# A change to a kernel

A Trainium2 kernel in Tile. Each change is traced through the code before it is run; then its result is given, and at the end why.

## The inputs

From the reference program:

~~~python
D_MODEL = 1024
BATCH = 1
SEQ = 512
DEPTH = 2
ROPE_BASE = 10000.0
NORM_EPS = 1e-6
MLA_HEADS = D_MODEL // 128
MLA_QK_NOPE = 128
MLA_QK_ROPE = 64
MLA_V_DIM = 128
MLA_Q_LORA = 3 * D_MODEL // 8
MLA_KV_LORA = D_MODEL // 8
ATTN_Q_BLOCK = 128
POOL_WINDOWS = (2, 4, 8, 16)
POOL_GROUPS = len(POOL_WINDOWS)
POOL_GROUP_DIM = D_MODEL // POOL_GROUPS
MIX_A = MLA_HEADS * MLA_V_DIM
MIX_B = POOL_GROUPS * POOL_GROUP_DIM
EVEN_MIX = MIX_A + MIX_B
EVEN_SPLITS = (MLA_Q_LORA, MLA_Q_LORA + MLA_KV_LORA, MLA_Q_LORA + MLA_KV_LORA + MLA_QK_ROPE,
               MLA_Q_LORA + MLA_KV_LORA + MLA_QK_ROPE + MIX_B)
EVEN_IN = EVEN_SPLITS[-1] + EVEN_MIX
RET_HEADS = D_MODEL // 256
RET_DK = 256
RET_DV = 512
RET_CHUNK = 128
RET_QK = RET_HEADS * RET_DK
RET_V = RET_HEADS * RET_DV
ODD_IN = 2 * RET_QK + 2 * RET_V
N_EVEN = (DEPTH + 1) // 2
N_ODD = DEPTH // 2
kernel_name = 'hybrid_mla_pool_retention_encoder'
_drawn_inputs = setup_inputs
def setup_inputs(seed: int = 0) -> dict:
    key = jax.random.key(seed)
    ks = jax.random.split(key, 24)
    f32 = jnp.float32
    nrm = lambda k, shape, scale: jax.random.normal(k, shape, f32) * scale
    gain = lambda k, shape: 1.0 + 0.05 * jax.random.normal(k, shape, f32)
    x = jax.random.normal(ks[0], (BATCH, SEQ, D_MODEL), f32)
    positions = (jnp.arange(SEQ, dtype=jnp.int32)[None, :]
                 + jax.random.randint(ks[1], (BATCH, 1), 0, 4096, dtype=jnp.int32))
    base_decay = jnp.log(2.0 ** (5.0 + jnp.arange(RET_HEADS, dtype=f32)) - 1.0)
    return {
        'x': x,
        'positions': positions,
        'a_norm_g': gain(ks[2], (N_EVEN, D_MODEL)),
        'a_w_in': nrm(ks[3], (N_EVEN, D_MODEL, EVEN_IN), D_MODEL ** -0.5),
        'a_q_norm_g': gain(ks[4], (N_EVEN, MLA_Q_LORA)),
        'a_w_uq': nrm(ks[5], (N_EVEN, MLA_Q_LORA, MLA_HEADS * (MLA_QK_NOPE + MLA_QK_ROPE)), MLA_Q_LORA ** -0.5),
        'a_kv_norm_g': gain(ks[6], (N_EVEN, MLA_KV_LORA)),
        'a_w_ukv': nrm(ks[7], (N_EVEN, MLA_KV_LORA, MLA_HEADS * (MLA_QK_NOPE + MLA_V_DIM)), MLA_KV_LORA ** -0.5),
        'a_pool_w': nrm(ks[8], (N_EVEN, POOL_GROUPS, POOL_GROUP_DIM, POOL_GROUP_DIM), POOL_GROUP_DIM ** -0.5),
        'a_pool_scale': 1.0 + 0.1 * jax.random.normal(ks[9], (N_EVEN, MIX_B), f32),
        'a_w_out': nrm(ks[10], (N_EVEN, EVEN_MIX, D_MODEL), EVEN_MIX ** -0.5),
        'r_norm_g': gain(ks[11], (N_ODD, D_MODEL)),
        'r_w_in': nrm(ks[12], (N_ODD, D_MODEL, ODD_IN), D_MODEL ** -0.5),
        'r_decay_fwd': base_decay[None, :] + 0.1 * jax.random.normal(ks[13], (N_ODD, RET_HEADS), f32),
        'r_decay_bwd': base_decay[None, :] + 0.1 * jax.random.normal(ks[14], (N_ODD, RET_HEADS), f32),
        'r_gn_g': gain(ks[15], (N_ODD, RET_V)),
        'r_w_out': nrm(ks[16], (N_ODD, RET_V, D_MODEL), RET_V ** -0.5),
        'final_norm_g': gain(ks[17], (D_MODEL,)),
    }
def setup_inputs(seed=0):
    import zlib
    import numpy as np
    out = dict(_drawn_inputs(seed))
    spreads = {}
    factors = {'a_q_norm_g': 8.0,
     'a_kv_norm_g': 8.0,
     'a_pool_scale': 5.135,
     'r_norm_g': 3.182,
     'r_gn_g': 6.355}
    for name, (base, spread) in spreads.items():
        noise = np.random.default_rng([zlib.crc32(name.encode()), seed]).standard_normal(out[name].shape)
        drawn = base * np.exp(spread * noise) if base else spread * noise
        out[name] = __import__('jax').numpy.asarray(drawn.astype(out[name].dtype))
    for name, factor in factors.items():
        out[name] = (out[name] * factor).astype(out[name].dtype)
    return out
~~~

## The kernel

This version passes the check below.

~~~python
import math
from contextlib import ExitStack
import numpy as np
import concourse.bass as bass
import concourse.tile as tile
from concourse import mybir
from concourse._compat import with_exitstack
from concourse.masks import make_identity
F32 = mybir.dt.float32
F32R = mybir.dt.float32r
I32 = mybir.dt.int32
I16 = mybir.dt.int16
AF = mybir.ActivationFunctionType
ALU = mybir.AluOpType
AX = mybir.AxisListType
P = 128
T = 512
DM = 1024
EPS = 1e-6
TWO_PI = 2.0 * math.pi
INV_2PI = 1.0 / TWO_PI
PIECES = (6.28125, 0.0019378662109375, -2.562999725341797e-06, 3.968374073792802e-09)
RND = 12582912.0
PI_LO = 3.1415925
WINDOWS = (2, 4, 8, 16)
PAD = 16
QN, KVN, PSC, RN, GN = 0, 3, 4, 12, 20
NVEC = 36
@with_exitstack
def trunk(ctx: ExitStack, tc: tile.TileContext, x, positions, a_norm_g, a_w_in, a_q_norm_g, a_w_uq,
          a_kv_norm_g, a_w_ukv, a_pool_w, a_pool_scale, a_w_out, r_norm_g, r_w_in, r_decay_fwd,
          r_decay_bwd, r_gn_g, r_w_out, final_norm_g, freqs, edges, out):
    nc = tc.nc
    sb = ctx.enter_context(tc.tile_pool(name="sb", bufs=1))
    ps = ctx.enter_context(tc.tile_pool(name="ps", bufs=1, space=bass.MemoryType.PSUM))
    count = [0]
    BUFS = {"hT": 16, "xT": 8, "y": 8, "V": 8, "qk": 8, "pt": 8, "t": 8, "l1": 13,
            "raw": 3, "wH": 3, "wL": 3, "sm": 24}
    PBUFS = {"mm": 4, "sc": 2, "tr": 2}
    def S(tag, shape=(P, T), dt=F32):
        count[0] += 1
        return sb.tile(list(shape), dt, tag=tag, name=f"{tag}_{count[0]}", bufs=BUFS[tag])
    def C(name, shape, dt=F32):
        return sb.tile(list(shape), dt, tag=name, name=name, bufs=1)
    def PS(tag):
        count[0] += 1
        return ps.tile([P, T], F32, tag=tag, name=f"{tag}_{count[0]}", bufs=PBUFS[tag])
    mm = nc.tensor.matmul
    act = nc.scalar.activation
    V = nc.vector
    G = nc.gpsimd
    pin = tc.keep_in_program_order
    def f(ap):
        return ap.bitcast(F32)
    def mm3(pt, lH, lL, rH, rL, st, sp, pin=False):
        i = mm(pt, lhsT=lH, rhs=rH, start=st, stop=False)
        if pin:
            tc.keep_in_program_order(i)
        mm(pt, lhsT=lH, rhs=rL, start=False, stop=False)
        mm(pt, lhsT=lL, rhs=rH, start=False, stop=sp)
    def split(src, tag):
        h = S(tag, dt=F32R)
        l = S(tag, dt=F32R)
        nc.scalar.copy(h, src)
        V.tensor_sub(l, src, f(h))
        return h, l
    def wunit(src, *dims):
        return wsplit(*wload(src, *dims))
    def wload(src, *dims):
        n = int(np.prod(dims))
        names = "abc"[:len(dims)]
        pat = f"p ({' '.join(names)}) -> p {' '.join(names)}"
        kw = dict(zip(names, dims))
        raw = S("raw", (P, 1024))
        rv = raw[:, :n].rearrange(pat, **kw) if len(dims) > 1 else raw[:, :n]
        if isinstance(src, list):
            for i, one in enumerate(src):
                nc.sync.dma_start(rv[:, :, i], one)
        else:
            nc.sync.dma_start(rv, src)
        return raw, n, pat, kw, len(dims)
    def wsplit(raw, n, pat, kw, nd, cuts=1, then=lambda i: i):
        h = S("wH", (P, 1024), F32R)
        l = S("wL", (P, 1024), F32R)
        for i in range(cuts):
            c = slice(i * n // cuts, (i + 1) * n // cuts)
            then(nc.scalar.copy(h[:, c], raw[:, c]))
            then(V.tensor_sub(l[:, c], raw[:, c], f(h[:, c])))
        if nd > 1:
            return h[:, :n].rearrange(pat, **kw), l[:, :n].rearrange(pat, **kw)
        return h[:, :n], l[:, :n]
    w_in = a_w_in[0]
    vrow0 = S("t")[:8, :P]
    nc.scalar.dma_start(vrow0, a_norm_g.rearrange("o (k p) -> (o k) p", p=P))
    xt = [[None] * 4 for _ in range(4)]
    def load_x(q):
        for i in range(2):
            v = S("l1").rearrange("p (t n) -> p t n", t=2)
            nc.sync.dma_start(v, x[0, i * 256:(i + 1) * 256, q * 256:(q + 1) * 256]
                              .rearrange("(t p) n -> p t n", p=P))
            xt[2 * i][q] = v[:, 0]
            xt[2 * i + 1][q] = v[:, 1]
    def w_cols(w, c0):
        return wunit(w[:, c0:c0 + P].rearrange("(k p) n -> p k n", p=P), 8, P)
    raws = []
    def load_pair(q):
        load_x(q)
        raws.append(wload(w_in[q * 256:(q + 1) * 256, 0:384].rearrange("(k p) n -> p k n", p=P), 2, 384))
    for q in range(3):
        load_pair(q)
    zero = S("t", dt=F32R)
    G.memset(f(zero), 0.0)
    warm = PS("sc")
    for i in range(6):
        mm(warm, lhsT=zero[:, 0:P], rhs=zero, start=True, stop=True)
    ident = C("ident", (P, P))
    make_identity(nc, ident)
    ones = C("ones", (P, P), F32R)
    G.memset(f(ones), 1.0)
    mhalf = C("mhalf", (P, 4))
    G.memset(mhalf, -0.5)
    vps = PS("tr")
    nc.tensor.transpose(vps[:, :8], vrow0, ident[:8, :8])
    cols0 = C("cols0", (P, 8))
    pin(V.tensor_copy(cols0, vps[:, :8]))
    cols = C("cols", (P, NVEC))
    def col(i):
        return cols[:, i:i + 1]
    def pow_mhalf(sums, scale):
        v = S("sm", (P, 4))
        V.tensor_scalar(out=v, in0=sums, scalar1=scale, scalar2=EPS, op0=ALU.mult, op1=ALU.add)
        r = S("sm", (P, 4))
        G.tensor_tensor(out=r, in0=v, in1=mhalf, op=ALU.pow)
        return r
    def token_sums(sq):
        h, l = split(sq, "t")
        pt = PS("tr")
        tc.keep_in_program_order(mm(pt, lhsT=ones, rhs=h, start=True, stop=False))
        mm(pt, lhsT=ones, rhs=l, start=False, stop=True)
        sums = S("sm", (P, 4))
        junk = S("t")
        for t in range(4):
            tk = slice(t * P, (t + 1) * P)
            V.scalar_tensor_tensor(out=junk[:, tk], in0=pt[:, tk], scalar=1.0, in1=ident, op0=ALU.mult,
                                   op1=ALU.mult, accum_out=sums[:, t:t + 1])
        return sums
    def bcast(r, scale=1.0):
        if scale != 1.0:
            rs = S("sm", (P, 4))
            V.tensor_scalar(out=rs, in0=r, scalar1=scale, scalar2=1.0, op0=ALU.mult, op1=ALU.mult)
            r = rs
        rh = S("sm", (P, 4), F32R)
        V.tensor_copy(rh, r)
        rl = S("sm", (P, 4))
        V.tensor_sub(rl, r, f(rh))
        dh = S("t", dt=F32R)
        dl = S("t", dt=F32R)
        for t in range(4):
            tk = slice(t * P, (t + 1) * P)
            V.tensor_scalar(out=dh[:, tk], in0=ident, scalar1=f(rh)[:, t:t + 1], scalar2=1.0,
                            op0=ALU.mult, op1=ALU.mult)
            act(dl[:, tk], ident, AF.Copy, scale=rl[:, t:t + 1])
        pt = PS("tr")
        tc.keep_in_program_order(mm(pt, lhsT=ones, rhs=dh, start=True, stop=False))
        mm(pt, lhsT=ones, rhs=dl, start=False, stop=True)
        return pt
    later = []
    def tick(n):
        for _ in range(min(n, len(later))):
            later.pop(0)()
    def tables(ci, sgn, tag, work):
        r, k, kh, c, s = S(work), S(work), S(work), S(tag), S(tag)
        def ts(out, a, s1, s2, o0, o1):
            later.append(lambda: V.tensor_scalar(out=out, in0=a, scalar1=s1, scalar2=s2, op0=o0, op1=o1))
        def stt(out, a, sc, b, o1=ALU.add):
            later.append(lambda: V.scalar_tensor_tensor(out=out, in0=a, scalar=sc, in1=b, op0=ALU.mult, op1=o1))
        later.append(lambda: pin(V.tensor_scalar(out=r, in0=posf, scalar1=fq[:, ci:ci + 1], scalar2=1.0,
                                                 op0=ALU.mult, op1=ALU.mult)))
        ts(k, r, INV_2PI, RND, ALU.mult, ALU.add)
        ts(k, k, RND, 1.0, ALU.subtract, ALU.mult)
        ts(kh, k, 1.0 / 4096.0, RND, ALU.mult, ALU.add)
        ts(kh, kh, RND, 4096.0, ALU.subtract, ALU.mult)
        stt(k, kh, -1.0, k)
        for part in (kh, k):
            for pc in PIECES[:3]:
                stt(r, part, -pc, r)
        stt(k, kh, 1.0, k)
        stt(r, k, -PIECES[3], r)
        ts(k, r, INV_2PI, RND, ALU.mult, ALU.add)
        ts(k, k, RND, 1.0, ALU.subtract, ALU.mult)
        for pc in PIECES:
            stt(r, k, -pc, r)
        ts(r, r, PI_LO, -PI_LO, ALU.min, ALU.max)
        later.append(lambda: act(s, r, AF.Sin, scale=sgn))
        stt(k, r, -1.0, r, ALU.min)
        later.append(lambda: act(c, k, AF.Sin, bias=fq[:, 3:4]))
        return c, s
    hH, hL, xT = [], [], []
    held = [PS("mm") for _ in range(3)]
    def x_pair(q):
        pts = []
        for k in (2 * q, 2 * q + 1):
            pt = PS(("tr", "tr", "sc", "sc")[k % 4])
            for t in range(4):
                nc.tensor.transpose(pt[:, t * P:(t + 1) * P], xt[t][q][:, (k % 2) * P:(k % 2 + 1) * P], ident)
            h = S("hT", dt=F32R)
            l = S("hT", dt=F32R)
            pin(act(h, pt, AF.Copy, scale=cols0[:, k:k + 1]))
            pin(V.scalar_tensor_tensor(out=l, in0=pt, scalar=cols0[:, k:k + 1], in1=f(h), op0=ALU.mult,
                                       op1=ALU.subtract))
            hH.append(h)
            hL.append(l)
            pts.append(pt)
        u = wsplit(*raws[q], cuts=2, then=pin)
        xT.extend([S("xT"), S("xT")])
        pin(nc.scalar.copy(xT[-2], pts[0]))
        pin(V.tensor_copy(xT[-1], pts[1]))
        return u
    us = [x_pair(0)]
    load_pair(3)
    fq = C("fq", (P, 4))
    nc.sync.dma_start(fq, freqs)
    posf = C("posf", (P, T))
    posi = S("V", dt=I32)
    nc.sync.dma_start(posi, positions[0].partition_broadcast(P))
    for q in range(4):
        if q < 3:
            us.append(x_pair(q + 1))
        uH, uL = us[q]
        for k in (2 * q, 2 * q + 1):
            for m in range(3):
                ms = slice(m * P, (m + 1) * P)
                mm3(held[m], uH[:, k % 2, ms], uL[:, k % 2, ms], hH[k], hL[k], k == 0, k == 7)
    pin(V.tensor_copy(posf, posi))
    vrow = S("t")[:NVEC, :P]
    for src, at, n in ((a_q_norm_g, QN, 3), (a_kv_norm_g, KVN, 1),
                       (a_pool_scale, PSC, 8), (r_norm_g, RN, 8), (r_gn_g, GN, 16)):
        nc.sync.dma_start(vrow[at:at + n, :], src.rearrange("o (k p) -> (o k) p", p=P))
    edge = C("edge", (P, 64))
    nc.sync.dma_start(edge, edges.partition_broadcast(P))
    dec = C("dec", (P, 8))
    nc.sync.dma_start(dec[:, 0:4], r_decay_fwd[0].partition_broadcast(P))
    nc.sync.dma_start(dec[:, 4:8], r_decay_bwd[0].partition_broadcast(P))
    vps = PS("tr")
    nc.tensor.transpose(vps[:, :NVEC], vrow, ident[:NVEC, :NVEC])
    V.tensor_copy(cols, vps[:, :NVEC])
    def gemm_T(w, c0, nm, evac, hH, hL):
        for m in range(nm):
            uH, uL = w_cols(w, c0 + m * P)
            pt = PS("mm")
            for k in range(8):
                mm3(pt, uH[:, k], uL[:, k], hH[k], hL[k], k == 0, k == 7)
            evac(m, pt)
            tick(2)
    cq = []
    def keep_R(m, pt):
        c = S("y")
        V.tensor_mul(c, pt, R)
        cq.append(c)
    ssq = C("ssq", (P, 16))
    for q in range(4):
        for t in range(4):
            junk = S("t")
            act(junk[:, 0:256], xt[t][q], AF.Square, accum_out=ssq[:, 4 * t + q:4 * t + q + 1])
    ss = S("sm", (P, 4))
    V.tensor_reduce(out=ss, in_=ssq.rearrange("p (t q) -> p t q", q=4), axis=AX.X, op=ALU.add)
    R = C("R", (P, T))
    rp = bcast(pow_mhalf(ss, 1.0 / DM))
    nc.scalar.copy(R, rp)
    for m in range(3):
        keep_R(m, held[m])
    gemm_T(w_in, 384, 1, keep_R, hH, hL)
    raw = S("raw", (P, 1024))
    r3 = raw[:, 0:512].rearrange("p (k n) -> p k n", k=8)
    nc.sync.dma_start(r3, w_in[:, 512:576].rearrange("(k p) n -> p k n", p=P))
    u = S("wH", (P, 1024), F32R)
    u3 = u.rearrange("p (k n) -> p k n", k=8)
    nc.scalar.copy(u3[:, :, 0:64], r3)
    V.tensor_sub(u3[:, :, 64:128], r3, f(u3[:, :, 0:64]))
    krp = PS("mm")
    for k in range(8):
        mm(krp, lhsT=u3[:, k], rhs=hH[k], start=k == 0, stop=False)
        mm(krp, lhsT=u3[:, k], rhs=hL[k], start=False, stop=k == 7)
    def rope_rows(pt, c, s):
        raw = S("t")
        sw = S("t")
        t1 = S("t")
        nc.scalar.copy(raw, pt)
        for b in range(4):
            o = b ^ 1
            nc.sync.dma_start(sw[b * 32:(b + 1) * 32], raw[o * 32:(o + 1) * 32])
        V.tensor_mul(t1, raw, c)
        V.tensor_mul(sw, sw, s)
        V.tensor_add(t1, t1, sw)
        return t1
    kr = S("y")
    low = S("t")
    nc.scalar.copy(low[0:64], krp[64:128])
    V.tensor_add(low[0:64], krp[0:64], low[0:64])
    V.tensor_mul(kr[0:64], low[0:64], R[0:64])
    nc.scalar.copy(kr[64:128], kr[0:64])
    def norm_T(cs, n, gcol, scale):
        sq = S("t")
        act(sq, cs[0], AF.Square)
        for c in cs[1:]:
            s2 = S("t")
            act(s2, c, AF.Square)
            V.tensor_add(sq, sq, s2)
        yield
        r = pow_mhalf(token_sums(sq), 1.0 / n)
        yield
        rb = bcast(r, scale)
        H, L = [], []
        for i, c in enumerate(cs):
            t = S("t")
            V.scalar_tensor_tensor(out=t, in0=c, scalar=col(gcol + i), in1=rb, op0=ALU.mult, op1=ALU.mult)
            h, l = split(t, "l1")
            H.append(h)
            L.append(l)
        yield H, L
    GATE = 1600
    gp = C("gp", (P, 2, T))
    def gate_in(mt):
        def ev(m, pt):
            V.tensor_mul(gp[:, mt % 2], pt, R)
        gemm_T(w_in, GATE + mt * P, 1, ev, hH, hL)
    def gate_pair():
        act(gp, gp, AF.Silu)
    POOL = 576
    W = T + 2 * PAD
    plu = {}
    def pool_in(gi):
        w = WINDOWS[gi]
        left = w // 2
        right = w - 1 - left
        dd = []
        def pool_ev(m, pt):
            u = S("pt", (P, W))
            G.memset(u[:, 0:PAD], 0.0)
            G.memset(u[:, PAD + T:], 0.0)
            V.tensor_mul(u[:, PAD:PAD + T], pt, R)
            cur, n, step = u, W, 1
            while step < w:
                nx = S("pt", (P, W))
                n -= step
                V.tensor_add(nx[:, 0:n], cur[:, 0:n], cur[:, step:step + n])
                cur = nx
                step *= 2
            at = PAD - left
            V.tensor_mul(cur[:, at:at + left], cur[:, at:at + left], edge[:, gi * 16:gi * 16 + left])
            if right:
                V.tensor_mul(cur[:, at + T - right:at + T], cur[:, at + T - right:at + T],
                             edge[:, gi * 16 + 8:gi * 16 + 8 + right])
            d = S("t")
            V.scalar_tensor_tensor(out=d, in0=cur[:, at:at + T], scalar=1.0 / w, in1=u[:, PAD:PAD + T],
                                   op0=ALU.mult, op1=ALU.subtract)
            dd.append(split(d, "qk"))
        gemm_T(w_in, POOL + gi * 256, 2, pool_ev, hH, hL)
        if gi % 2 == 0:
            plu[0] = wunit(a_pool_w[0, gi:gi + 2].rearrange("g (k p) n -> p (g k) n", p=P), 4, 256)
        return dd
    def pool_out(gi, dd, ytag, gated=False):
        plus = plu[0]
        res = []
        if not gated:
            gate_in(8 + gi * 2)
            gate_in(9 + gi * 2)
        gate_pair()
        for m in range(2):
            pt = PS("mm")
            for k in range(2):
                ms = slice(m * P, (m + 1) * P)
                mm3(pt, plus[0][:, (gi % 2) * 2 + k, ms], plus[1][:, (gi % 2) * 2 + k, ms],
                    dd[k][0], dd[k][1], k == 0, k == 1)
            y = S("t")
            V.scalar_tensor_tensor(out=y, in0=pt, scalar=col(PSC + gi * 2 + m), in1=gp[:, m],
                                   op0=ALU.mult, op1=ALU.mult)
            res.append(split(y, ytag))
        return res
    norms = [norm_T(cq[0:3], 384, QN, 192.0 ** -0.5), norm_T(cq[3:4], 128, KVN, 1.0)]
    for n in norms:
        next(n)
    dd = pool_in(0)
    for n in norms:
        next(n)
    gate_in(8)
    (qnH, qnL), (kvH, kvL) = [next(n) for n in norms]
    kvH, kvL = kvH[0], kvL[0]
    gate_in(9)
    ys = pool_out(0, dd, "y", True)
    uq = a_w_uq[0].rearrange("(k p) (h c) -> p k h c", p=P, c=192)
    ukv = a_w_ukv[0].rearrange("p (h c) -> p h c", c=256)
    wout = a_w_out[0]
    def w_out_quarter(kq, ys, evac):
        for mp in range(4):
            uH, uL = wunit(wout[kq * 512:(kq + 1) * 512, mp * 256:(mp + 1) * 256]
                           .rearrange("(k p) n -> p k n", p=P), 4, 256)
            for m2 in range(2):
                pt = PS("mm")
                for k in range(4):
                    mm3(pt, uH[:, k, m2 * P:(m2 + 1) * P], uL[:, k, m2 * P:(m2 + 1) * P],
                        ys[k][0], ys[k][1], k == 0, k == 3)
                evac(mp * 2 + m2, pt)
                tick(3)
    def add_xT(m, pt):
        V.tensor_add(xT[m], pt, xT[m])
    def values(g4):
        uH, uL = wunit(ukv[:, g4 * 4:(g4 + 1) * 4, 128:256], 4, P)
        uH = uH.rearrange("p a b -> p (a b)")
        uL = uL.rearrange("p a b -> p (a b)")
        vH, vL = [], []
        for t in range(4):
            pt = PS("mm")
            tk = slice(t * P, (t + 1) * P)
            mm3(pt, kvH[:, tk], kvL[:, tk], uH, uL, True, True)
            h, l = split(pt, "V")
            vH.append(h)
            vL.append(l)
        return vH, vL
    def q_rope(pair):
        uH, uL = wunit([uq[:, :, 2 * pair + i, 128:192] for i in range(2)], 3, 2, 64)
        pt = PS("mm")
        for k in range(3):
            mm3(pt, uH[:, k].rearrange("p a b -> p (a b)"), uL[:, k].rearrange("p a b -> p (a b)"),
                qnH[k], qnL[k], k == 0, k == 2)
        q = rope_rows(pt, CA, SA)
        s0 = S("l1", dt=F32R)
        s1 = S("l1", dt=F32R)
        nc.scalar.copy(s0[0:64], q[0:64])
        V.tensor_sub(s0[64:128], q[0:64], f(s0[0:64]))
        nc.scalar.copy(s1[64:128], q[64:128])
        V.tensor_sub(s1[0:64], q[64:128], f(s1[64:128]))
        return s0, s1
    knu = {}
    def qk_nope(h):
        uH, uL = wunit(uq[:, :, h, 0:128], 3, P)
        pt = PS("mm")
        for k in range(3):
            mm3(pt, uH[:, k], uL[:, k], qnH[k], qnL[k], k == 0, k == 2)
        q = split(pt, "qk")
        if h % 2 == 0:
            knu[0] = wunit(ukv[:, h:h + 2, 0:128], 2, P)
        uH, uL = knu[0]
        pt = PS("mm")
        mm3(pt, uH[:, h % 2], uL[:, h % 2], kvH, kvL, True, True)
        return q, split(pt, "qk")
    def scores(q, k, st):
        es = []
        for t in range(4):
            tk = slice(t * P, (t + 1) * P)
            pt = PS("sc")
            mm3(pt, q[0][:, tk], q[1][:, tk], k[0], k[1], True, False)
            mm(pt, lhsT=st[:, tk], rhs=KH, start=False, stop=False)
            mm(pt, lhsT=st[:, tk], rhs=KL, start=False, stop=True)
            mx = S("sm", (P, 4))
            V.tensor_reduce(out=mx[:, 0:1], in_=pt, axis=AX.X, op=ALU.max, negate=True)
            e = S("t")
            act(e, pt, AF.Exp, bias=mx[:, 0:1], accum_out=mx[:, 1:2])
            V.reciprocal(mx[:, 2:3], mx[:, 1:2])
            if t % 2:
                act(e, e, AF.Copy, scale=mx[:, 2:3])
            else:
                V.tensor_scalar_mul(e, e, mx[:, 2:3])
            es.append(e)
        return es
    def probs_T(es):
        pH, pL = [], []
        for j in range(4):
            pt = PS("tr")
            for t in range(4):
                nc.tensor.transpose(pt[:, t * P:(t + 1) * P], es[t][:, j * P:(j + 1) * P], ident)
            h, l = split(pt, "pt")
            pH.append(h)
            pL.append(l)
        return pH, pL
    def head_out(pp, vv, hc, g):
        pH, pL = pp
        pt = PS("mm")
        cs = slice(hc * P, (hc + 1) * P)
        for j in range(4):
            mm3(pt, vv[0][j][:, cs], vv[1][j][:, cs], pH[j], pL[j], j == 0, j == 3)
        y = S("t")
        V.tensor_mul(y, pt, g)
        return split(y, "y")
    CA, SA = tables(0, fq[:, 2:3], "l1", "V")
    ys += pool_out(1, pool_in(1), "y")
    w_out_quarter(2, ys, add_xT)
    tick(99)
    kq = rope_rows(kr, CA, SA)
    KH, KL = split(kq, "l1")
    vv = values(0)
    st = q_rope(0)
    qk = qk_nope(0)
    ys = []
    prev = None
    gate_in(0)
    for h in range(8):
        es = scores(qk[0], qk[1], st[h % 2])
        if prev is not None:
            ys.append(head_out(*prev))
        if h == 4:
            vv = values(1)
        if h < 7:
            qk = qk_nope(h + 1)
        if h < 7:
            gate_in(h + 1)
        if h % 2 == 0:
            gate_pair()
        if h == 4:
            w_out_quarter(0, ys, add_xT)
            ys = []
        if h % 2 == 0 and h < 6:
            nst = q_rope(h // 2 + 1)
        if h % 2 == 1:
            st = nst
        prev = (probs_T(es), vv, h % 4, gp[:, h % 2])
    dd2 = pool_in(2)
    ys.append(head_out(*prev))
    ys2 = pool_out(2, dd2, "V") + pool_out(3, pool_in(3), "V")
    cosr, sinr = tables(1, 1.0, "l1", "qk")
    w_out_quarter(1, ys, add_xT)
    tick(99)
    na = S("sm", (P, 8))
    V.scalar_tensor_tensor(out=na, in0=dec, scalar=-1.0, in1=dec, op0=ALU.mult, op1=ALU.min)
    ex = S("sm", (P, 8))
    act(ex, na, AF.Exp)
    den = S("sm", (P, 8))
    V.tensor_scalar(out=den, in0=ex, scalar1=2.0, scalar2=1.0, op0=ALU.add, op1=ALU.mult)
    V.reciprocal(den, den)
    z = S("sm", (P, 8))
    V.tensor_mul(z, ex, den)
    z2 = S("sm", (P, 8))
    V.tensor_mul(z2, z, z)
    acc8 = S("sm", (P, 8))
    V.tensor_scalar(out=acc8, in0=z2, scalar1=1.0 / 19, scalar2=1.0 / 17, op0=ALU.mult, op1=ALU.add)
    for n in range(15, 0, -2):
        V.tensor_mul(acc8, acc8, z2)
        V.tensor_scalar(out=acc8, in0=acc8, scalar1=1.0 / n, scalar2=1.0, op0=ALU.add, op1=ALU.mult)
    V.tensor_mul(acc8, acc8, z)
    lg = C("lg", (P, 8))
    V.tensor_scalar(out=lg, in0=dec, scalar1=0.0, scalar2=1.0, op0=ALU.min, op1=ALU.mult)
    V.scalar_tensor_tensor(out=lg, in0=acc8, scalar=-2.0, in1=lg, op0=ALU.mult, op1=ALU.add)
    nlb = C("nlb", (P, 8))
    V.tensor_scalar(out=nlb, in0=lg, scalar1=-1.0, scalar2=1.0, op0=ALU.mult, op1=ALU.mult)
    E = T + 3 * P
    idx = S("l1", (P, 1024), I16)[:, :E]
    idi = S("raw", (P, 1024), I32)[:, :E]
    G.iota(idi, pattern=[[1, E]], base=-3 * P, channel_multiplier=-1)
    G.tensor_copy(idx, idi)
    h2H, h2L = [None] * 8, [None] * 8
    sqs = S("l1")
    def close_layer(m, pt):
        V.tensor_add(xT[m], pt, xT[m])
        h = S("hT", dt=F32R)
        l = S("hT", dt=F32R)
        act(h, xT[m], AF.Copy, scale=col(RN + m))
        V.scalar_tensor_tensor(out=l, in0=xT[m], scalar=col(RN + m), in1=f(h), op0=ALU.mult, op1=ALU.subtract)
        h2H[m], h2L[m] = h, l
    w_out_quarter(3, ys2, close_layer)
    def decay(h):
        e = gp.rearrange("p a b -> p (a b)")[:, :E]
        V.tensor_scalar(out=e, in0=idx, scalar1=nlb[:, 4 + h:5 + h], scalar2=1.0, op0=ALU.mult, op1=ALU.mult)
        V.scalar_tensor_tensor(out=e, in0=idx, scalar=lg[:, h:h + 1], in1=e, op0=ALU.mult, op1=ALU.min)
        act(e, e, AF.Exp)
        return [e[:, (3 - j) * P:(3 - j) * P + T] for j in range(4)]
    wr = r_w_in[0]
    wo = r_w_out[0]
    acc = [[None] * 2 for _ in range(4)]
    def acc_in(hf):
        pts = [PS(tag) for tag in ("tr", "tr", "sc", "sc")]
        for t in range(4):
            for k in range(4):
                nc.tensor.transpose(pts[t][:, k * P:(k + 1) * P], xT[hf * 4 + k][:, t * P:(t + 1) * P], ident)
        return pts
    def acc_set(hf, pts):
        for t in range(4):
            a = S("xT")
            nc.scalar.copy(a, pts[t])
            acc[t][hf] = a
    def qk_gemm(c0, n=2):
        pts = []
        gemm_T(wr, c0, n, lambda m, pt: pts.append(pt), h2H, h2L)
        return pts
    def rope_pair(pts):
        a, b, c, d = S("t"), S("t"), S("t"), S("t")
        V.tensor_mul(a, pts[0], cosr)
        V.tensor_mul(c, pts[0], sinr)
        V.tensor_mul(b, pts[1], sinr)
        V.tensor_mul(d, pts[1], cosr)
        V.tensor_sub(a, a, b)
        V.tensor_add(c, c, d)
        return split(a, "qk"), split(c, "qk")
    def r_values(h):
        pts = [PS("mm") for _ in range(4)]
        for kp in range(4):
            uH, uL = wunit(wr[kp * 256:(kp + 1) * 256, 2048 + h * T:2048 + (h + 1) * T]
                           .rearrange("(k p) n -> p k n", p=P), 2, T)
            for k2 in range(2):
                k = kp * 2 + k2
                for t in range(4):
                    tk = slice(t * P, (t + 1) * P)
                    mm3(pts[t], h2H[k][:, tk], h2L[k][:, tk], uH[:, k2], uL[:, k2], k == 0, k == 7)
        vH, vL = [], []
        for t in range(4):
            v = S("t")
            sm = S("sm", (P, 4))
            act(v, pts[t], AF.Copy, scale=r2[:, t:t + 1], accum_out=sm[:, 0:1])
            V.tensor_scalar(out=sm[:, 1:2], in0=sm[:, 0:1], scalar1=-1.0 / T, scalar2=1.0, op0=ALU.mult, op1=ALU.mult)
            hh = S("V", dt=F32R)
            ll = S("V", dt=F32R)
            act(hh, v, AF.Identity, bias=sm[:, 1:2])
            V.scalar_tensor_tensor(out=ll, in0=v, scalar=sm[:, 1:2], in1=f(hh), op0=ALU.add, op1=ALU.subtract)
            vH.append(hh)
            vL.append(ll)
        return vH, vL
    def r_scores(q, k, ds):
        sH, sL = [], []
        for j in range(4):
            tk = slice(j * P, (j + 1) * P)
            pt = PS("sc")
            for i in range(2):
                mm3(pt, k[i][0][:, tk], k[i][1][:, tk], q[i][0], q[i][1], i == 0, i == 1)
            s = S("t")
            V.scalar_tensor_tensor(out=s, in0=pt, scalar=0.0625, in1=ds[j], op0=ALU.mult, op1=ALU.mult)
            a, b = split(s, "pt")
            sH.append(a)
            sL.append(b)
        return sH, sL
    def r_gates(h, m0=0, n=4):
        gs = []
        def ev(m, pt):
            t = S("t")
            V.tensor_mul(t, pt, R)
            g = S("l1")
            act(g, t, AF.Silu)
            gs.append(g)
        gemm_T(wr, 4096 + h * T + m0 * P, n, ev, h2H, h2L)
        return gs
    def r_head_out(h, vv, ss, gs, ytag):
        ys = []
        sq = None
        for m in range(4):
            ms = slice(m * P, (m + 1) * P)
            pt = PS("mm")
            for j in range(4):
                mm3(pt, vv[0][j][:, ms], vv[1][j][:, ms], ss[0][j], ss[1][j], j == 0, j == 3)
            t = S("t")
            act(t, pt, AF.Square)
            if sq is None:
                sq = t
            else:
                V.tensor_add(sq, sq, t)
            y = S("t")
            V.scalar_tensor_tensor(out=y, in0=pt, scalar=col(GN + h * 4 + m), in1=gs[m], op0=ALU.mult, op1=ALU.mult)
            ys.append(split(y, ytag))
        return ys, sq
    def r_out(h, ys, rs, last=False, mid=None):
        for hf in range(2):
            us = [wunit(wo[h * T + i * 256:h * T + (i + 1) * 256, hf * T:(hf + 1) * T]
                        .rearrange("(k p) n -> p k n", p=P), 2, T) for i in range(2)]
            for t in range(4):
                tk = slice(t * P, (t + 1) * P)
                n = 2 if last and hf == 1 and t == 3 else 1
                for c in range(n):
                    cs = slice(c * T // n, (c + 1) * T // n)
                    pt = PS("mm")
                    for k in range(4):
                        mm3(pt[:, :T // n], ys[k][0][:, tk], ys[k][1][:, tk], us[k // 2][0][:, k % 2, cs],
                            us[k // 2][1][:, k % 2, cs], k == 0, k == 3)
                    if mid and hf == 0 and t == 0:
                        mid()
                    a = acc[t][hf][:, cs]
                    V.scalar_tensor_tensor(out=a, in0=pt[:, :T // n], scalar=rs[:, t:t + 1], in1=a,
                                           op0=ALU.mult, op1=ALU.add)
                    if last:
                        finish(t, hf, c, n)
    fsum = C("fsum", (P, 12))
    gF = []
    scaled = {}
    mean = {}
    def finish(t, hf, c, n):
        cs = slice(c * T // n, (c + 1) * T // n)
        a = acc[t][hf][:, cs]
        junk = S("t")
        at = 8 + c if n > 1 else hf * 4 + t
        act(junk[:, cs], a, AF.Square, accum_out=fsum[:, at:at + 1])
        if c == 0:
            scaled[t, hf] = S("t")
        V.tensor_mul(scaled[t, hf][:, cs], a, gF[hf][:, cs])
        if hf == 0:
            mean[t] = S("sm", (P, 4))
            V.tensor_scalar(out=mean[t][:, 0:1], in0=fsum[:, at:at + 1], scalar1=1.0 / DM, scalar2=EPS,
                            op0=ALU.mult, op1=ALU.add)
            return
        V.scalar_tensor_tensor(out=mean[t][:, 0:1], in0=fsum[:, at:at + 1], scalar=1.0 / DM, in1=mean[t][:, 0:1],
                               op0=ALU.mult, op1=ALU.add)
        if c == n - 1:
            scale_out(t)
    def scale_out(t):
        s1 = mean[t]
        G.tensor_tensor(out=s1[:, 2:3], in0=s1[:, 0:1], in1=mhalf[:, 0:1], op=ALU.pow)
        for i in range(2):
            b = scaled[t, i]
            if t < 3:
                G.tensor_scalar(out=b, in0=b, scalar1=s1[:, 2:3], scalar2=1.0, op0=ALU.mult, op1=ALU.mult)
            elif i == 0:
                V.tensor_scalar_mul(b, b, s1[:, 2:3])
            else:
                act(b, b, AF.Copy, scale=s1[:, 2:3])
            nc.sync.dma_start(out[0, t * P:(t + 1) * P, i * T:(i + 1) * T], b)
    pend = None
    for h in range(4):
        if h == 0:
            pts = acc_in(0)
            pq = qk_gemm(0, 1)
            act(sqs, xT[0], AF.Square)
            for m in range(1, 8):
                t = S("t")
                act(t, xT[m], AF.Square)
                V.tensor_add(sqs, sqs, t)
            acc_set(0, pts)
            pq += qk_gemm(P, 1)
            r2 = pow_mhalf(token_sums(sqs), 1.0 / DM)
            pk = qk_gemm(1024, 1)
            rp = bcast(r2)
            nc.scalar.copy(R, rp)
            V.tensor_mul(cosr, cosr, R)
            V.tensor_mul(sinr, sinr, R)
        else:
            pq = qk_gemm(h * 256)
            pk = qk_gemm(1024 + h * 256, 1)
            pend.append(pow_mhalf(token_sums(psq), 1.0 / T))
        q = rope_pair(pq)
        k = rope_pair(pk + qk_gemm(1024 + h * 256 + P, 1))
        if h == 0:
            acc_set(1, acc_in(1))
        if pend is not None and h < 3:
            r_out(*pend)
        ds = decay(h)
        if h == 0:
            gs = r_gates(h, 0, 2)
        vv = r_values(h)
        ss = r_scores(q, k, ds)
        gs = gs + r_gates(h, 2, 2) if h == 0 else r_gates(h)
        ys, sq = r_head_out(h, vv, ss, gs, "y" if h < 3 else "hT")
        if h == 3:
            for i in range(2):
                gt = S("l1")
                nc.scalar.dma_start(gt, final_norm_g[i * T:(i + 1) * T].partition_broadcast(P))
                gF.append(gt)
            own = []
            r_out(*pend, mid=lambda: own.append(pow_mhalf(token_sums(sq), 1.0 / T)))
            r_out(h, ys, own[0], last=True)
        pend, psq = [h, ys], sq
_INS = ['x', 'positions', 'a_norm_g', 'a_w_in', 'a_q_norm_g', 'a_w_uq', 'a_kv_norm_g', 'a_w_ukv',
        'a_pool_w', 'a_pool_scale', 'a_w_out', 'r_norm_g', 'r_w_in', 'r_decay_fwd', 'r_decay_bwd',
        'r_gn_g', 'r_w_out', 'final_norm_g']
def _constants():
    def inv(dim):
        e = (np.arange(0, dim, 2, dtype=np.float32) / np.float32(dim)).astype(np.float64)
        return (np.float32(1.0) / np.power(10000.0, e).astype(np.float32)).astype(np.float32)
    p = np.arange(P)
    freqs = np.stack([inv(64)[p % 32], inv(256)[p], np.where(p % 64 < 32, -1.0, 1.0),
                      np.full(P, math.pi / 2)], axis=1).astype(np.float32)
    edges = np.ones((4, 2, 8), np.float32)
    for g, w in enumerate(WINDOWS):
        left = w // 2
        right = w - 1 - left
        for i in range(left):
            edges[g, 0, i] = w / (i + right + 1)
        for i in range(right):
            edges[g, 1, i] = w / (left + right - i)
    return freqs, edges.reshape(64)
def kernel(**inputs):
    import concourse.bacc as _bacc
    from concourse.bass_utils import run_bass_kernel_spmd as _run
    nc = _bacc.Bacc("TRN2", target_bir_lowering=False, num_devices=1)
    arrays, args = {}, []
    given = {n: np.ascontiguousarray(inputs[n]) for n in _INS}
    given['freqs'], given['edges'] = _constants()
    for name, a in given.items():
        arrays[f"in_{name}_dram"] = a
        args.append(nc.dram_tensor(f"in_{name}_dram", a.shape, mybir.dt.from_np(a.dtype), kind="ExternalInput").ap())
    args.append(nc.dram_tensor("out_0_dram", (1, T, DM), F32, kind="ExternalOutput").ap())
    with tile.TileContext(nc) as tc:
        trunk(tc, *args)
    r = _run(nc, [arrays], core_ids=[0])
    return r.results[0]["out_0_dram"]
~~~

## The check

Each version is built for the chip and then run in the instruction-level simulator with its race detector on. The run must end, and the outputs must be finite and agree with the reference within bounds. A version can fail by a data race, a semaphore race, a deadlock, NaN or inf, wrong values, a read of memory that it has not written, or a refusal by the build. The simulator fills memory that was never written with NaN and refuses most reads of bytes that still belong to an earlier tile. Tile gives a tile its slot at its first write; tiles of one tag take their slots in the order in which the code first writes them, while other ready work may be reordered; a deadlock over slots is found when the kernel is built.

## Change 1, to the kernel above

~~~diff
--- before.py
+++ after.py
@@ -34,8 +34,8 @@
     sb = ctx.enter_context(tc.tile_pool(name="sb", bufs=1))
     ps = ctx.enter_context(tc.tile_pool(name="ps", bufs=1, space=bass.MemoryType.PSUM))
     count = [0]
-    BUFS = {"hT": 16, "xT": 8, "y": 8, "V": 8, "qk": 8, "pt": 8, "t": 8, "l1": 13,
-            "raw": 3, "wH": 3, "wL": 3, "sm": 24}
+    BUFS = {"hT": 16, "xT": 9, "y": 8, "V": 8, "qk": 8, "pt": 8, "t": 9, "l1": 12,
+            "raw": 4, "wH": 3, "wL": 3, "sm": 24}
     PBUFS = {"mm": 4, "sc": 2, "tr": 2}
     def S(tag, shape=(P, T), dt=F32):
         count[0] += 1
~~~

### Trace

1. The diff has one hunk, the `BUFS` dictionary. `xT` goes from 8 to 9 slots of 2048 B, `t` from 8 to 9 of 2048 B, `l1` from 13 to 12 of 2048 B, and `raw` from 3 to 4 of 4096 B. PSUM tags, shapes and instructions are unchanged.

2. Does SBUF still hold it? Bytes per partition: hT 32768, xT 18432, y, V and qk 16384 each, pt 8 × 2176 = 17408 (W = 544), t 18432, l1 24576, raw 16384, wH and wL 12288 each, sm 24 × 32 = 768. These sum to 202496. Constants padded to 32 B: ident and ones 1024, mhalf, cols0 and fq 96, cols 160, posf 2048, edge 256, dec 32, ssq 64, R 2048, gp 4096, lg and nlb 64, fsum 64, in all 9952. The total is 212448. The Trainium skill's SBUF page gives 224 KiB active less 16 KiB of descriptor scratch, about 208 KiB or 212992 B. That leaves only a few hundred bytes, so space closes, narrowly.

3. Can the larger `xT`, `t` and `raw` pools hurt? The eight residual tiles fit in nine. The accumulators (`a = S("xT")`) come to eight more and replace residual tiles after `acc_in`. An extra slot only lets a first write happen earlier, and Tile orders reuse by release. No line indexes a slot number, so these three raise no fault of their own.

4. `l1`, first use: `load_x` runs four times with two tiles each, 8 live. Their last readers are the transposes and `act(junk[:, 0:256], xt[t][q], AF.Square, ...)`. Eight of twelve slots suffice, and none of those readers needs an `l1` slot.

5. `l1`, second use: `h, l = split(t, "l1")` in `norm_T`. The q norm has three chunks, 6 tiles; the kv norm has one, 2 tiles. Four can take free slots and the rest follow the x tiles. Afterwards 8 are live: `qnH`, `qnL`, `kvH`, `kvL`.

6. `l1`, third use: `CA, SA = tables(0, fq[:, 2:3], "l1", "V")` adds 2, making 10. `KH, KL = split(kq, "l1")` adds 2, making 12. Every slot is now occupied.

7. The next first writes are in `q_rope(0)`: `nc.scalar.copy(s0[0:64], q[0:64])`, then `s1`. Demand is 14. How does 13 work in the passing code? There `s0` takes slot 13 and `s1` waits. `scores` for h = 0 reads only `st[0]`, so `s0` is released after it and `s1` takes that slot for h = 1. The pair then rotates through one slot, `s0` of the next pair following `s1`. The disagreement with 13 is thus resolved: one rotating slot is the minimum.

8. With 12, can one of the twelve be released before `s0` is written? `KH` and `KL` are read by `mm(pt, lhsT=st[:, tk], rhs=KH, ...)` in every `scores`; in head 0's, `st` is `s0`. They cannot be released first.

9. `qnH` and `qnL` are read by `qk_nope(1)` to `qk_nope(7)`. Each call takes four `qk` tiles of 8 slots. Heads 0 and 1 fill them; head 2 needs head 0's tiles, which are read by `scores` for h = 0, which waits for `s0`. All six tiles stay.

10. `kvH` and `kvL` are needed by later `qk_nope` calls and by `values(1)`. The latter needs `V` slots held by `values(0)` until `head_out` for head 3. Both stay.

11. `CA` and `SA` are read by `rope_rows` in `q_rope(1)` to `q_rope(3)`. Could those run ahead, since other ready work may be reordered? Their `raw`, `sw` and `t1` tiles have tag `t`, first written after `e = S("t")` of head 0 in code order. The first `e` is written by the `Exp` over the PSUM tile that needs `st[0]`. First-write order within the tag therefore blocks them, and the ninth `t` slot does not alter that order. Both stay.

12. All twelve occupants have a remaining reader behind `s0`, and `s0` needs one of their slots. This is a closed cycle independent of timing, and the work in steps 4 to 6 reaches it.

13. Weighing: the space sum closes by a few hundred bytes on an approximate limit, which leaves a small chance of a refusal. The `l1` cycle holds on every schedule, and slot allocation during the build should find it. The forecast is a deadlock at `q_rope(0)`, before any numerical result exists.

Verdict before the run: it deadlocks (chance of passing: 3 in 100).

### Result

The version deadlocked.

~~~text
DeadlockException: Deadlock detected!
Tile l1_266_1163 (needed by I-1165, InstTensorCopy from kernel.py::429) is waiting for a slot of tag 'l1' of pool 'sb' (bufs=12); all of that tag's slots are held by l1_150_634, l1_151_635, l1_153_640, l1_154_641, l1_156_646, l1_157_647, l1_164_669, l1_165_670, l1_181_735, l1_182_736, l1_242_1093, l1_243_1094.
Tile sc_290_1259 (needed by I-1260, InstMatmult from kernel.py::56) is waiting for a slot of tag 'sc' of pool 'ps' (bufs=2); all of that tag's slots are held by sc_284_1235, sc_287_1247.
Tile wH_391_1652 (needed by I-1654, InstTensorCopy from kernel.py::87) is waiting for a slot of tag 'wH' of pool 'sb' (bufs=3); all of that tag's slots are held by wH_347_1483, wH_353_1503, wH_359_1517.
Tile raw_446_1868 (needed by I-1869, InstDMACopy from kernel.py::80) is waiting for a slot of tag 'raw' of pool 'sb' (bufs=4); all of that tag's slots are held by raw_390_1650, raw_399_1678, raw_403_1711, raw_440_1848.
If the tiles on a line above must be live at the same time, raise bufs= for their tag or give some of them another tag.
  line 785, in kernel: with tile.TileContext(nc) as tc:
~~~

## Trying a fix

Steps 6 to 12 found this fault: `l1_266_1163` is `s0` of `q_rope(0)`, and the twelve holders are the eight norm tiles, `SA`, `CA`, `KH` and `KL`. Demand is twelve plus one rotating slot. A repair must supply that slot; the ninth `xT` slot is idle during attention.

~~~diff
--- before.py
+++ after.py
@@ -425,6 +425,6 @@
                 qnH[k], qnL[k], k == 0, k == 2)
         q = rope_rows(pt, CA, SA)
-        s0 = S("l1", dt=F32R)
-        s1 = S("l1", dt=F32R)
+        s0 = S("xT", dt=F32R)
+        s1 = S("xT", dt=F32R)
         nc.scalar.copy(s0[0:64], q[0:64])
         V.tensor_sub(s0[64:128], q[0:64], f(s0[0:64]))
~~~

Twelve `l1` occupants now fit twelve slots, and `s0`, `s1` rotate through the ninth `xT` slot as they did through the thirteenth `l1` slot. The residuals are written earlier and the accumulators later, after `scores` for head 7 frees the last `s1`. Later `l1` use peaks near eleven. Space stays at 212448 B, so the narrow margin of a few hundred bytes and an unseen second wait are the remaining risks. Chance of passing: 90 in 100.

The patched version passed the check.

The run confirms that the patched lines cure the deadlock for the check and that the build accepts 212448 B; the patched version was not run on a chip. All of `BUFS` stays as the change set it, and `s0` and `s1` still alternate through one slot. Given up is the ninth `xT` slot as a spare until the last `s1` is released. A recount puts the later `l1` use at seven tiles in code order (`idx`, `cosr`, `sinr` and one head's four gates), not near eleven. Sending `SA` alone to `xT` would be another mend by the same count.

## Why change 1 failed

The deciding rule, that a tile needs a free slot of its tag at its first write, is in the stated check and in the message. A reader of an occupant that itself waits on that write can never free the slot.

On a chip. The build stops while the instructions are being ordered, so no program exists and nothing reaches a chip.

The trace in hindsight. The forecast was right and reached the real cause. Step 7 decided it, by finding that 13 slots work only because one rotates. Steps 8 to 11 then showed that each of the twelve holders is stuck. Step 2's total of 212448 B holds on recount, and the patched version has the same total, so its pass settles the doubt about space. It also keeps nine `xT`, nine `t` and four `raw` slots, which bears out step 3, with the ninth `xT` slot now used by `s0` and `s1`.

To carry over. When a change takes a slot from a tag, adds a tile to it or lengthens the life of one, count the tiles of that tag whose last readers come after the next first write, and check whether those readers depend, also through other tags' slots, on that write. A rotating pair needs at least one slot beyond the long-lived tiles.
